# A change to a kernel

A Trainium2 kernel in Tile. Each change is traced through the code before it is run; then its result is given, and at the end why.

## The inputs

From the reference program:

~~~python
D_MODEL = 1024
BATCH = 1
SEQ = 1024
DEPTH = 1
GRID_W = 64
N_HEADS = 8
N_KV_HEADS = 2
HEAD_DIM = 64
ROPE_THETA = 10000.0
Q_BLOCK = 128
SSD_D_INNER = 1024
SSD_HEAD_DIM = 64
SSD_N_HEADS = SSD_D_INNER // SSD_HEAD_DIM
SSD_GROUPS = 2
SSD_HEADS_PER_GROUP = SSD_N_HEADS // SSD_GROUPS
SSD_D_STATE = 128
SSD_CONV_W = 5
SSD_CHUNK = 128
PEER_HEADS = 8
PEER_N_KEYS = 128
PEER_N_EXPERTS = PEER_N_KEYS * PEER_N_KEYS
PEER_D_QUERY = 256
PEER_D_HALF = PEER_D_QUERY // 2
PEER_TOPK = 16
PEER_TOKEN_BLOCK = 128
N_BRANCH = 2
EPS = 1e-6
ATT_Q_W = N_HEADS * HEAD_DIM
ATT_KV_W = N_KV_HEADS * HEAD_DIM
SSD_XBC_W = SSD_D_INNER + 2 * SSD_GROUPS * SSD_D_STATE
GATE_W = N_BRANCH * D_MODEL
IN_W = ATT_Q_W + 2 * ATT_KV_W + SSD_D_INNER + SSD_XBC_W + 2 * SSD_N_HEADS + GATE_W
kernel_name = 'hybrid_gqa_ssd_peer_encoder_block'
~~~

The reference program's inputs, by name, type and shape:

~~~text
x: float32 [1, 1024, 1024]
c: float32 [1, 1024]
ada_w: float32 [1, 1024, 6144]
ada_b: float32 [1, 6144]
norm1_w: float32 [1, 1024]
w_in: float32 [1, 1024, 5408]
q_gain: float32 [1, 64]
k_gain: float32 [1, 64]
conv_w: float32 [1, 5, 1536]
conv_b: float32 [1, 1536]
dt_bias_f: float32 [1, 16]
dt_bias_b: float32 [1, 16]
a_log_f: float32 [1, 16]
a_log_b: float32 [1, 16]
d_skip: float32 [1, 16]
ssd_norm_w: float32 [1, 1024]
w_attn_up: float32 [1, 512, 1024]
w_ssd_up: float32 [1, 1024, 1024]
w_out: float32 [1, 1024, 1024]
norm2_w: float32 [1, 1024]
peer_w_query: float32 [1, 1024, 2048]
peer_keys1: float32 [1, 8, 128, 128]
peer_keys2: float32 [1, 8, 128, 128]
peer_u: float32 [1, 16384, 1024]
peer_v: float32 [1, 16384, 1024]
final_norm_w: float32 [1024]
~~~

## The kernel

This version passes the check below. Parts that the changes do not touch are left out, as marked.

~~~python
from collections import deque
from contextlib import ExitStack
import numpy as np
import concourse.bass as bass
import concourse.tile as tile
from concourse import mybir
from concourse._compat import with_exitstack
F32 = mybir.dt.float32
FR = mybir.dt.float32r
BF = mybir.dt.bfloat16
I32 = mybir.dt.int32
U32 = mybir.dt.uint32
AF = mybir.ActivationFunctionType
OP = mybir.AluOpType
AX = mybir.AxisListType
# ... lines 16 to 31 stand in the diff
VG = 4
ROUTE = 2.3
QPOOL = 2
RSTEPS = 18
LEAD = 0.0
GTB = 1
PB = 7
NGA = 4
GB = 7
# ... lines 41 to 48 stand in the diff
SB = 3
NSTG = 2
WH = 2
WL = 2
VB = 3
M0 = 2
TBLK = max(w for w in range(4, 65, 4) if TA % w == 0)
C_ADAB, C_N1, C_N2, C_FN, C_SN, C_CW, C_CB, C_DS, C_QG, C_KG = 0, 48, 56, 64, 72, 80, 140, 152, 160, 161
N_COLS = 162
K_ID, K_SEL, K_ONE, K_FOLD, N_KA = 0, 128, 640, 768, 832
K_BSEL, K_QSEL, N_KN, K_HSEL, K_U, K_L, K_GT, K_LT, N_KB = 0, 32, 544, 544, 1568, 1696, 1824, 1952, 2080
K_IO, K_I50, N_KR = 0, 128, 178
PARKED = [c for c in range(128) if (c + 1) * NPARK // 128 > c * NPARK // 128]
PAIRS = [(a, b) for a in range(16) for b in range(16) if (a + 1) * (b + 1) <= 16]
LENS = [16 // (a + 1) for a in range(16)]
STARTS = [sum(LENS[:a]) for a in range(16)]
# ... lines 65 to 101 left out
def block(ctx, tc, A, out, dbg=None):
    nc = tc.nc
    dbg = dbg or {}
    V, ACT, PE, POOL = nc.vector, nc.scalar, nc.tensor, nc.gpsimd
# ... lines 106 to 109 left out
    def pool(name, side="left", space=None):
        kw = {"space": space} if space is not None else {"side": side}
# ... lines 112 to 130 left out
    sb_d = scratch([7, 128, D], "sb_d")
# ... lines 132 to 134 left out
    a_d = scratch([NPARK, 128, TA], "a_d")
    G_d = scratch([128, TA // TBLK, 128, TBLK], "G_d")
    h2t_d = scratch([NB, 128, D], "h2t_d")
# ... lines 138 to 145 left out
    def split(src, hi, lo, eng=None):
        ACT.copy(hi, src)
        (eng or POOL).tensor_tensor(lo, src, f32(hi), op=OP.subtract)
    wp = pool("wp")
    def weights(src, kd, eng=None):
        hi = wp.tile([128, 8, 128], FR, name="wh", bufs=WH)
        lo = wp.tile([128, 8, 128], FR, name="wl", bufs=WL)
        for k in range(0, kd, 4):
            raw = wp.tile([128, 4, 128], F32, name="wr", bufs=WR)
# ... lines 155 to 157 left out
    def mm3(o, w, x, first, last):
        (wh, wl), (xh, xl) = w, x
        PE.matmul(o, lhsT=wh, rhs=xh, start=first, stop=False)
        PE.matmul(o, lhsT=wh, rhs=xl, start=False, stop=False)
        PE.matmul(o, lhsT=wl, rhs=xh, start=False, stop=last)
    def sums(sq, acc, n, first, last, sel=None):
        q = n // 4
        for i in range(4):
            PE.matmul(acc[32 * i:32 * i + 32, :q], lhsT=one[:, 0:32] if sel is None else sel,
                      rhs=sq[:, i * q:(i + 1) * q], start=first, stop=last)
    def rstd(p, acc, n, scale, bufs=1):
        q = n // 4
        t, r, w = (p.tile([128, q], F32, name=f"rstd{i}_{q}", bufs=bufs) for i in range(3))
        V.tensor_scalar(t, acc[:, :q], scale, EPS, op0=OP.mult, op1=OP.add)
        ACT.activation(r, t, AF.Sqrt)
        V.reciprocal(r, r)
        for _ in range(2):
            V.tensor_tensor(w, r, r, op=OP.mult)
            V.scalar_tensor_tensor(w, w, -0.5, t, op0=OP.mult, op1=OP.mult)
            V.scalar_tensor_tensor(r, w, 1.5, r, op0=OP.add, op1=OP.mult)
        return r
    def rbcast(o, rs, n, sel=None):
        q = n // 4
        w = n if n <= 512 else n // 2
        for i in range(4):
            s, at = divmod(i * q, w)
            dst = o[:, s, at:at + q] if n > 512 else o[:, at:at + q]
            PE.matmul(dst, lhsT=(ka[:, K_SEL + 128 * i:K_SEL + 128 * (i + 1)] if sel is None else sel[:, 128 * i:128 * (i + 1)]),
                      rhs=rs, start=True, stop=True, skip_group_check=True)
        return o if n > 512 else o[:, :n]
# ... lines 188 to 190 left out
    def P1():
        return psA.tile([128, 512], F32, name="pb", bufs=2)
# ... lines 193 to 196 left out
    def ada(i0, i1, new, cs):
        for i in range(i0, i1):
            at = new()
            nc.sync.dma_start(at, A["adaT"][i])
            V.scalar_tensor_tensor(at, at, 1.0, cs, op0=OP.mult, op1=OP.mult, accum_out=mod[:, i:i + 1])
        V.tensor_add(mod[:, i0:i1], mod[:, i0:i1], cols[:, C_ADAB + i0:C_ADAB + i1])
    def condition(cs):
        nc.sync.dma_start(cs, A["cv"].to_broadcast([128, D]))
        ACT.activation(cs, cs, AF.Silu)
        return cs
    def at_tile():
        return p0.tile([128, D], F32, name="at", bufs=NAT)
    done = manual("DVE", "Pool", "Activation")
    cs = condition(p0.tile([128, D], F32, name="cs"))
    def shift_scale(m):
        ada(m, m + 1, at_tile, cs)
        ada(8 + m, 9 + m, at_tile, cs)
        V.scalar_tensor_tensor(A1[:, m:m + 1], mod[:, 8 + m:9 + m], 1.0, cols[:, C_N1 + m:C_N1 + m + 1], op0=OP.add, op1=OP.mult)
# ... lines 215 to 220 left out
    acc = P1()
    for m in range(8):
        sq = p0.tile([128, S], F32, name="sq", bufs=2)
        ACT.activation(sq, xt[:, m], AF.Square)
        sums(sq, acc, S, m == 0, m == 7)
    raws = [p0.tile([128, 8, 128], F32, name="w3r", bufs=2) for _ in range(2)]
    for m, raw in zip(FIRST[1:], raws):
        nc.sync.dma_start(raw, A["wi"][m])
    r = rstd(p0, acc, S, 1.0 / D)
# ... lines 230 to 233 left out
    rb = p0.tile([128, S], F32, name="rb")
    ACT.copy(v2(rb), rbcast(P2(), r, S))
    O3 = [P2() for _ in FIRST]
    for m in range(8):
        (POOL if m > 1 else V).tensor_tensor(xt[:, m], xt[:, m], rb, op=OP.mult)
    for m in range(8):
# ... lines 240 to 242 left out
        for (wh, wl), o in zip(W3, O3):
            for j in range(2):
                js = slice(j * 512, (j + 1) * 512)
                mm3(o[:, j], (wh[:, m], wl[:, m]), (hh[:, m, js], hl[:, m, js]), m == 0, m == 7)
# ... lines 247 to 250 left out
    def w_in(m, dest):
        wh, wl = weights(A["wi"][m], 8)
        for j in range(2):
            o = dest(j)
            for kd in range(8):
                js = slice(j * 512, (j + 1) * 512)
                mm3(o, (wh[:, kd], wl[:, kd]), (hh[:, kd, js], hl[:, kd, js]), kd == 0, kd == 7)
# ... lines 258 to 270 left out
    def raw_tile(m):
        raw = pr.tile([128, S], F32, name="raw", bufs=5)
        o = P2()
        for j, oj in w_in(m, lambda j: o[:, j]):
            ACT.copy(raw[:, j * 512:(j + 1) * 512], oj)
        return raw
    def norms(m, raw):
        sq = pr.tile([128, S], F32, name="sq")
        ACT.activation(sq, raw, AF.Square)
        acc = P1()
        sums(sq, acc, S, True, True, kb[:, K_BSEL:K_BSEL + 32])
        return m, raw, rstd(pr, acc, S, 1.0 / 64, 3)
    def values_of(raw):
        o = P2()
        for b in range(8):
            PE.transpose(o[:, b // 4, (b % 4) * 128:(b % 4 + 1) * 128], raw[:, b * 128:(b + 1) * 128], ident)
        ov = o.rearrange("p s (b k d) -> p (s b) k d", b=4, k=2)
        ACT.copy(vs[:, :, :, 0, :], ov)
        V.tensor_tensor(vs[:, :, :, 1, :], ov, f32(vs)[:, :, :, 0, :], op=OP.subtract)
    def heads(m, raw, r):
        rb = rbcast(P2(), r, S, kb[:, K_QSEL:K_QSEL + 512])
        g = cols[:, C_KG:C_KG + 1] if m == 4 else cols[:, C_QG:C_QG + 1]
        V.scalar_tensor_tensor(v2(raw), v2(raw), g, rb, op0=OP.mult, op1=OP.mult)
# ... lines 294 to 296 left out
        V.tensor_tensor(sw, sw, sin, op=OP.mult)
        V.tensor_tensor(raw, raw, sw, op=OP.add)
        dump("qk", m, raw)
        a, b = raw[0:64], raw[64:128]
        if m < 4:
            e, f = qs[2 * m], qs[2 * m + 1]
            ACT.copy(e[0:64], a)
            V.tensor_tensor(e[64:128], a, f32(e)[0:64], op=OP.subtract)
            ACT.copy(f[64:128], b)
            V.tensor_tensor(f[0:64], b, f32(f)[64:128], op=OP.subtract)
        else:
            for g, src in ((0, a), (1, b)):
                own = f32(kh[g])[g * 64:g * 64 + 64]
                for s in range(2):
                    ACT.copy(kh[g][s * 64:s * 64 + 64], src)
# ... lines 312 to 314 left out
    for m, o in zip(FIRST, O3):
        raw = pr.tile([128, S], F32, name="raw", bufs=5)
        ACT.copy(v2(raw), o)
# ... lines 318 to 324 left out
    last = raw_tile(5)
# ... lines 326 to 328 left out
    values_of(last)
# ... lines 330 to 339 left out
    def conv_tiles():
        for m in (8, 9, 10, 11, 12, 0, 1, 2, 3, 4, 5, 6, 7):
            if m == 12:
                for j, o in w_in(18, lambda j: psB.tile([128, 512], F32, name="w", bufs=1)):
                    ACT.copy(dr[:, j * 512:(j + 1) * 512], o[0:32])
# ... lines 345 to 349 left out
            for j, o in w_in(6 + m, lambda j: psB.tile([128, 512], F32, name="w", bufs=1)):
                ACT.copy(pad[:, 2 + j * 512:2 + (j + 1) * 512], o)
            cv = pc.tile([128, S], F32, name="cv", bufs=2)
            for k in range(5):
# ... lines 354 to 356 left out
                else:
                    V.scalar_tensor_tensor(cv, pad[:, k:k + S], w, cv, op0=OP.mult, op1=OP.add)
# ... lines 359 to 361 left out
            V.scalar_tensor_tensor(cv, th, 1.0, cv, op0=OP.add, op1=OP.mult)
            nc.sync.dma_start(xs_d[:, m], cv)
            yield
    def probabilities(g, qb):
        for r in range(4):
            h = 4 * g + r
            o = psB.tile([128, 2, 512], F32, name="s", bufs=2)
            for j in range(2):
                for i, kk in enumerate((kh[g], kl[g])):
                    PE.matmul(o[:, j], lhsT=qs[h][:, qb * 128:(qb + 1) * 128], rhs=kk[:, j * 512:(j + 1) * 512],
                              start=(i == 0), stop=(i == 1))
            st = pt.tile([128, 4], F32, name="st", bufs=6)
            V.tensor_reduce(st[:, 0:1], o, axis=AX.XY, op=OP.max)
            V.tensor_scalar(st[:, 1:2], st[:, 0:1], -0.125, None, op0=OP.mult)
            p = pt.tile([128, S], F32, name="p", bufs=PB)
            ACT.activation(v2(p), o, AF.Exp, bias=st[:, 1:2], scale=0.125, accum_out=st[:, 2:3])
            V.reciprocal(st[:, 3:4], st[:, 2:3])
            V.tensor_scalar(p, p, st[:, 3:4], None, op0=OP.mult)
            yield p
    def values(g, qb, P):
        oo = psB.tile([128, 512], F32, name="oo")
        def halves_of(sb):
            tp = psB.tile([128, 512], F32, name="tp", bufs=2)
            for r in range(4):
                PE.transpose(tp[:, r * 128:(r + 1) * 128], P[r][:, sb * 128:(sb + 1) * 128], ident)
# ... lines 387 to 391 left out
        for sb in range(8):
            (th, tl), ahead = ahead, halves_of(sb + 1) if sb < 7 else None
            w = vs[:, sb, g].rearrange("p a d -> p (a d)")
            PE.matmul(oo, lhsT=w, rhs=th, start=(sb == 0), stop=False)
            PE.matmul(oo, lhsT=w, rhs=tl, start=False, stop=(sb == 7))
# ... lines 397 to 399 left out
        at = pt.tile([128, 2, 128], F32, name="at")
# ... lines 401 to 427 left out
    for _ in vals:
        pass
    for _ in conv:
# ... lines 431 to 461 left out
    def fill():
        for m in range(24 - NGA):
            for j, o in w_in(19 + m, lambda j: W1()):
                t = ss.tile([128, 512], F32, name="zg", bufs=2)
                js = slice(j * 512, (j + 1) * 512)
# ... lines 467 to 478 left out
        for m in range(4):
            for j in range(2):
                js = slice(j * 512, (j + 1) * 512)
                t = p.tile([128, 512], F32, name="gt", bufs=3)
                nc.sync.dma_start(t, att_d[:, m, js])
                split(t, am[:, m, js], am[:, 4 + m, js], V)
        for m in range(8):
            wh, wl = weights(A["wau"][m], 4)
            part1.append(p.tile([128, S], F32, name="mh", bufs=8))
            for j in range(2):
                js = slice(j * 512, (j + 1) * 512)
                gt = p.tile([128, 512], F32, name="gt", bufs=3)
# ... lines 491 to 501 left out
        for _ in range(min(k, steps - KEEP)):
            steps -= 1
            next(filler, None)
    def discretize():
# ... lines 506 to 515 left out
        V.tensor_scalar(s_, e_, 2.0, None, op0=OP.add)
        V.reciprocal(s_, s_)
        V.tensor_tensor(s_, s_, e_, op=OP.mult)
        V.tensor_tensor(q_, s_, s_, op=OP.mult)
        V.tensor_scalar(p_, q_, 1.0 / 17, None, op0=OP.mult)
        for k in (15, 13, 11, 9, 7, 5, 3):
            V.scalar_tensor_tensor(p_, p_, 1.0 / k, q_, op0=OP.add, op1=OP.mult)
        V.scalar_tensor_tensor(p_, p_, 1.0, s_, op0=OP.add, op1=OP.mult)
        V.tensor_scalar(vv, vv, 0.0, None, op0=OP.max)
        V.scalar_tensor_tensor(dt, p_, 2.0, vv, op0=OP.mult, op1=OP.add)
# ... lines 526 to 529 left out
        dump("dt", slice(None), dt)
# ... lines 531 to 533 left out
        PE.matmul(o[:, 0, :256], lhsT=mGT, rhs=af, start=True, stop=True)
        PE.matmul(o[:, 1, :256], lhsT=mLT, rhs=af, start=True, stop=True)
# ... lines 536 to 538 left out
        V.tensor_tensor(dd, dd, dt, op=OP.mult)
        o = C1()
        PE.matmul(o[:, :256], lhsT=one, rhs=af, start=True, stop=True)
        ACT.activation(tot.rearrange("p c h -> p (c h)"), o[:, :256], AF.Exp)
        ACT.copy(mr[:, 0], mGT)
        ACT.copy(mr[:, 1], mLT)
    def tokens(c):
        cl = slice(c * 128, (c + 1) * 128)
# ... lines 547 to 549 left out
        for m in range(8):
            PE.transpose(o[:, m // 4, (m % 4) * 128:(m % 4 + 1) * 128], xc[:, m], ident)
        xk = ss.tile([128, D], F32, name="xk")
        ACT.copy(v2(xk), o)
        return xc, xk
    def states(c, d, xc, xk):
        o = C1()
        for g in range(2):
            PE.transpose(o[:, g * 128:(g + 1) * 128], xc[:, 8 + g], ident)
        bk = ss.tile([128, 256], F32, name="bk")
        ACT.copy(bk, o[:, :256])
        xd = ss.tile([128, D], F32, name="xd")
# ... lines 562 to 564 left out
        for g in range(2):
            PE.matmul(o[:, g], lhsT=bk[:, g * 128:(g + 1) * 128], rhs=xd[:, g * 512:(g + 1) * 512], start=True, stop=True)
        return o
    def advance(src, o, c, d):
        dst = ss.tile([128, D], F32, name="St", bufs=2)
        if src is None:
            ACT.copy(v2(dst), o)
            return dst
        t = ss.tile([128, D], F32, name="adv")
        V.tensor_tensor(t.rearrange("p (h d) -> p h d", h=16), src.rearrange("p (h d) -> p h d", h=16),
                        tot[:, c, 16 * d:16 * d + 16].unsqueeze(2).to_broadcast([128, 16, 64]), op=OP.mult)
        V.tensor_tensor(v2(dst), o, v2(t), op=OP.add)
        return dst
    def outputs(c, xc, xk, Sf):
        o = C1()
        for g in range(2):
            PE.matmul(o[:, g * 128:(g + 1) * 128], lhsT=xc[:, 8 + g], rhs=xc[:, 10 + g], start=True, stop=True,
                      skip_group_check=True)
# ... lines 583 to 587 left out
        for d, msk in ((0, mU), (1, mL)):
            PE.matmul(o[0:16, d * 128:(d + 1) * 128], lhsT=av[:, c, 16 * d:16 * d + 16], rhs=msk, start=True, stop=True,
                      skip_group_check=True)
# ... lines 591 to 593 left out
        if c < 7:
            Sb = ss.tile([128, D], F32, name="Sb")
            nc.sync.dma_start(Sb, sb_d[c])
        dirs = [d for d in range(2) if (Sf, Sb)[d] is not None]
        ds = slice(dirs[0], dirs[-1] + 1)
        for g in range(2):
            R = []
# ... lines 601 to 608 left out
            for j in range(2):
                for i, (w, r) in enumerate(R):
                    PE.matmul(o[:, j], lhsT=w, rhs=r[:, 4 * j:4 * j + 4], start=(i == 0), stop=(i == 3))
# ... lines 612 to 616 left out
            for r in range(8):
                V.scalar_tensor_tensor(M[:, r], cb[:, 0, g], dt[:, c, 8 * g + r:8 * g + r + 1], M[:, r],
                                       op0=OP.mult, op1=OP.add)
            V.tensor_tensor(M, M, E, op=OP.mult)
            y = C1()
            for r in range(8):
                h = 8 * g + r
                PE.matmul(y[64 * (r % 2):64 * (r % 2) + 64, (r // 2) * 128:(r // 2 + 1) * 128],
                          lhsT=xk[:, h * 64:(h + 1) * 64], rhs=M[:, r], start=True, stop=True, skip_group_check=True)
            od = C2()
            for d in dirs:
                for j in range(4):
                    PE.matmul(od[:, d, j * 128:(j + 1) * 128],
                              lhsT=kb[0:16, K_HSEL + 128 * (4 * g + j):K_HSEL + 128 * (4 * g + j + 1)],
                              rhs=dec[:, d], start=True, stop=True, skip_group_check=True)
            de = ss.tile([128, 2, 512], F32, name="de", bufs=2)
            ACT.copy(de[:, ds], od[:, ds])
            of = C2()
            for d in dirs:
                st = (Sf, Sb)[d]
                for j in range(4):
                    hs = slice((8 * g + 2 * j) * 64, (8 * g + 2 * j + 2) * 64)
                    PE.matmul(of[:, d, j * 128:(j + 1) * 128], lhsT=st[:, hs], rhs=xc[:, 10 + g],
                              start=True, stop=True, skip_group_check=True)
            V.tensor_tensor(de[:, ds], of[:, ds], de[:, ds], op=OP.mult)
            yt = ss.tile([128, 4, 128], F32, name="yt", bufs=2)
            ytf = yt.rearrange("p a l -> p (a l)")
            V.tensor_tensor(ytf, y, de[:, dirs[0]], op=OP.add)
            if len(dirs) == 2:
                V.tensor_tensor(ytf, ytf, de[:, 1], op=OP.add)
            for j in range(4):
                m = 4 * g + j
                V.scalar_tensor_tensor(yt[:, j], xc[:, m], cols[:, C_DS + m:C_DS + m + 1], yt[:, j], op0=OP.mult, op1=OP.add)
# ... lines 650 to 654 left out
            if g == 0:
                oq = C1()
                qr = slice(32 * (c // 2), 32 * (c // 2) + 32)
            for j in range(4):
                PE.matmul(oq[qr, :128], lhsT=one[:, 0:32], rhs=zt[:, j], start=(g == 0 and j == 0),
                          stop=(g == 1 and j == 3))
            step(FSTEP)
        ACT.copy(ysum[qr, (c % 2) * 128:(c % 2) * 128 + 128], oq[qr, :128])
    def cl_(c):
        return slice(c * 128, (c + 1) * 128)
# ... lines 665 to 683 left out
    def P1():
        return psD.tile([128, 512], F32, name="pb", bufs=4)
    def flat(ap):
        return ap.rearrange("p s w -> p (s w)")
    spare.append(P1)
    r = rstd(dtp, ysum, S, 1.0 / D)
    for _ in range(KEEP // 2):
        next(filler, None)
    rb = flat(rbcast(P2(), r, S))
# ... lines 693 to 697 left out
    bx = bp.tile([128, NB, 128], F32, name="bx")
    bidx = bp.tile([128, NB, 128], I32, name="bidx")
    bg = bp.tile([128, NB, 128], F32, name="bg")
# ... lines 701 to 704 left out
    def firsts(nm, dt):
        return [la.tile([128, TQ], dt, name="b" + nm, bufs=8) for _ in range(8)]
    def others(nm, dt):
        return [hx.tile([128, TA], dt, name="a" + nm, bufs=8) for _ in range(8)]
    def halves(nm, dt):
        return list(zip(firsts(nm, dt), others(nm, dt)))
    def part(x, m, t0, n):
        return x[m][0][:, t0:t0 + n] if t0 + n <= TQ else x[m][1][:, t0 - TB:t0 - TB + n]
    def long(name, bufs=2):
        return (lt if name == "t" else lg).tile([128, S], F32, name=name, bufs=bufs)
    def spread(t, hi, lo, m):
        for t0, n in ((0, TQ), (TQ, S - TQ)):
            split(t[:, t0:t0 + n], part(hi, m, t0, n), part(lo, m, t0, n), None if t0 else V)
    def product(w, xh, xl, consume):
        wh, wl = w
        for t0, n in CUTS:
            o = P1()[:, :n]
            for kd in range(8):
                mm3(o, (wh[:, kd], wl[:, kd]), (part(xh, kd, t0, n), part(xl, kd, t0, n)), kd == 0, kd == 7)
            consume(t0, n, o)
    yy = halves("h", F32)
    for m in range(8):
        for t0, n in ((0, TQ), (TQ, S - TQ)):
            nc.sync.dma_start(part(yy, m, t0, n), y_d[:, m, t0:t0 + n])
    yh, yl = halves("h", FR), halves("l", FR)
    for m in range(8):
        t = long("t")
        for t0, n in ((0, TQ), (TQ, S - TQ)):
            V.scalar_tensor_tensor(t[:, t0:t0 + n], part(yy, m, t0, n), cols[:, C_SN + m:C_SN + m + 1], rb[:, t0:t0 + n],
# ... lines 734 to 736 left out
    for _ in filler:
        pass
    ada(16, 48, lambda: long("sq"), condition(long("t")))
    V.scalar_tensor_tensor(A2, mod[:, 32:40], 1.0, cols[:, C_N2:C_N2 + 8], op0=OP.add, op1=OP.mult)
    dump("mod", slice(None), mod)
    def side(k):
        return lg.tile([128, (TQ, TA)[k]], F32, name=f"gt{k}", bufs=2)
    ml = la1.tile([128, 8, S], FR, name="am")
    mh = []
    for m in range(8):
        gts = [side(0)[:, :TQ], side(1)[:, :S - TQ]]
        for gt, c0 in zip(gts, (0, TQ)):
# ... lines 749 to 751 left out
        def gate(t0, n, o):
            c0 = TQ if t0 else 0
            gt = gts[t0 > 0]
            c = slice(c0, c0 + gt.shape[-1])
            V.tensor_tensor(gt[:, t0 - c0:t0 - c0 + n], o, gt[:, t0 - c0:t0 - c0 + n], op=OP.mult)
            if t0 + n == c.stop:
                V.tensor_tensor(gt, gt, part1[m][:, c], op=OP.add)
                split(gt, mh[m][:, c], ml[:, m, c])
                dump("merged", (m, slice(None), c), gt)
        product(weights(A["wsu"][m], 8), yh, yl, gate)
    x1 = halves("h", F32)
    squares = {}
    def total(lo, acc):
        if lo in squares:
            m, sq = squares.pop(lo)
            sums(sq, acc, sq.shape[-1], m == 0, m == 7)
    def mixed_out(cuts, acc):
        lo, hi = cuts[0][0], sum(cuts[-1])
        W, O = {}, {}
        def begin(m):
            W[m] = weights(A["wo"][m], 8)
            O[m] = [P1()[:, :n] for _, n in cuts]
        def onto(m, kds):
            wh, wl = W[m]
            for (t0, n), o in zip(cuts, O[m]):
                for kd in kds:
                    mm3(o, (wh[:, kd], wl[:, kd]), (mh[kd][:, t0:t0 + n], ml[:, kd, t0:t0 + n]), kd == 0, kd == 7)
        early = 2 if lo == 0 else 0
        for m in range(early):
            begin(m)
            onto(m, range(7))
        for m in range(8):
            xt = side(int(lo > 0))
            nc.sync.dma_start(xt[:, :hi - lo], A["xT"][:, m, lo:hi])
            if m >= early:
                begin(m)
            onto(m, range(7 if m < early else 0, 8))
            total(lo, acc)
            sq = long("sq")
            for (t0, n), o in zip(cuts, O[m]):
                V.scalar_tensor_tensor(part(x1, m, t0, n), o, mod[:, 16 + m:17 + m], xt[:, t0 - lo:t0 - lo + n],
                                       op0=OP.mult, op1=OP.add)
            new = TQ if lo else 0
            nc.sync.dma_start(x1_d[:, m, new:hi], part(x1, m, new, hi - new))
            ACT.activation(sq[:, lo:hi], part(x1, m, lo, hi - lo), AF.Square)
            squares[lo] = m, sq[:, lo:hi]
            yield
    def normed(cuts, acc):
        lo, hi = cuts[0][0], sum(cuts[-1])
        n = hi - lo
        total(lo, acc)
        r = rstd(lt, acc, n, 1.0 / D)
        yield
        rb = rbcast(P1() if n <= 512 else P2(), r, n)
        rbs = [rb] if n <= 512 else [rb[:, j, :n // 2] for j in range(2)]
        yield
        for m in range(8):
            t = long("t")
            for (t0, n), rb in zip(cuts, rbs):
                V.scalar_tensor_tensor(t[:, t0:t0 + n], part(x1, m, t0, n), A2[:, m:m + 1], rb, op0=OP.mult, op1=OP.mult)
            h = t[:, lo:hi]
            ACT.activation(h, h, AF.Identity, bias=mod[:, 24 + m:25 + m], scale=1.0)
            split(h, part(xh, m, lo, hi - lo), part(xl, m, lo, hi - lo))
            if lo == 0:
                o = P1()
                for b in range(NB):
                    PE.transpose(o[:, b * 128:b * 128 + 128], t[:, b * 128:b * 128 + 128], ident)
                hc = lg.tile([128, NB, 128], F32, name="hc", bufs=2)
                ACT.copy(hc, o[:, :NB * 128].rearrange("p (b c) -> p b c", b=NB))
                nc.sync.dma_start(h2t_d[:, :, m * 128:m * 128 + 128].rearrange("b p c -> p b c"), hc)
            dump("h2", (m, slice(None), slice(lo, hi)), h)
            yield
    ends = CUTS[:1], CUTS[1:]
    accs = P1(), P1()
    for _ in mixed_out(ends[0], accs[0]):
# ... lines 827 to 829 left out
    for m, _ in enumerate(mixed_out(ends[1], accs[1])):
        next(norm, None)
        if m > 1:
            next(norm, None)
    for _ in norm:
# ... lines 835 to 837 left out
    rt = pool("rt", "right")
    kr = rt.tile([128, N_KR], F32, name="kr")
# ... lines 840 to 844 left out
    h2h, h2l = ([x[m][1] for m in range(8)] for x in (xh, xl))
    ip = pool("ip", "right")
    bw = pool("bw", "right")
    best = [bw.tile([128, 4, 2, 8, 16], F32, name="best", bufs=2) for _ in range(2)]
    where = [bw.tile([128, 4, 2, 8, 16], U32, name="where", bufs=2) for _ in range(2)]
    sp = pool("sp", "right")
    keys = sp.tile([128, 16, 128], F32, name="keys")
    nc.sync.dma_start(keys, A["keys"])
    def query(w, q, cuts):
        wh, wl = w
        for t0, n in cuts:
            o = P1()[:, :n]
            for kd in range(8):
                mm3(o, (wh[:, kd], wl[:, kd]), (part(xh, kd, t0, n), part(xl, kd, t0, n)), kd == 0, kd == 7)
            ACT.copy(q[:, t0:t0 + n], o)
            yield n * 24 * 4.2e-4
# ... lines 861 to 870 stand in the diff
        t = sp.tile([128, 128], F32, name="st", bufs=2)
        v, w = best[b // 4][:, b % 4, x, h], where[b // 4][:, b % 4, x, h]
        V.max(v[:, 0:8], s)
        V.match_replace(t, v[:, 0:8], s, NEG)
        V.max(v[:, 8:16], t)
        V.max_index(w[:, 0:8], v[:, 0:8], s)
        V.max_index(w[:, 8:16], v[:, 8:16], t)
    def new_q():
        return sp.tile([128, S], F32, name="q", bufs=2)
    norm = normed(ends[1], accs[1])
    next(norm)
    for m in range(16):
        q = new_q()
        for _ in query(weights(A["wq"][m], 8), q, CUTS[:1]):
            pass
        if m % 2 or not m:
            next(norm)
        s = score(m, q, range(NB))
        for b in range(NB):
            top(m, s[:, b], b)
    psD.release()
    psE = pool("psE", space=PSUM)
    def P1():
        return psE.tile([128, 512], F32, name="pb", bufs=6)
    def wide():
        return psE.tile([128, 2, 512], F32, name="gx")
    routed = {}
    ready = []
    def route(blk):
        def T(shape, name, dt=F32, bufs=1):
            return rd.tile(shape, dt, name=name, bufs=bufs)
        v = best[blk // 4][:, blk % 4]
        fi = T([128, 2, 8, 16], "rf")
        V.tensor_copy(fi, where[blk // 4][:, blk % 4])
        V.tensor_scalar(fi[:, 0], fi[:, 0], 128.0, None, op0=OP.mult)
        cand = T([128, 8, NCAND], "rc")
        cidx = T([128, 8, NCAND], "rx")
        for a in list(range(5)) + [5, 8]:
# ... lines 909 to 911 left out
            for src, dst in ((v, cand), (fi, cidx)):
                if nb > 1:
                    V.tensor_tensor(dst[:, :, s0:s0 + na * nb].rearrange("p h (a b) -> p h a b", a=na),
                                    src[:, 0, :, a:a + na].unsqueeze(3).to_broadcast([128, 8, na, nb]),
                                    src[:, 1, :, 0:nb].unsqueeze(2).to_broadcast([128, 8, na, nb]), op=OP.add)
                else:
                    V.tensor_tensor(dst[:, :, s0:s0 + na], src[:, 0, :, a:a + na],
                                    src[:, 1, :, 0:1].to_broadcast([128, 8, na]), op=OP.add)
        yield
        sc = T([128, 8, 16], "rs")
        pos = T([128, 8, 16], "rp", U32)
        for h in range(8):
            tmp = T([128, NCAND], "ru", bufs=2)
# ... lines 925 to 932 left out
        pf = T([128, 8, 16], "rq")
        V.tensor_copy(pf, pos)
        ex = T([128, 8, 16], "re")
        g = T([128, 8, 16], "rg")
# ... lines 937 to 939 left out
        def picked(h):
            V.tensor_reduce(ex[:, h], oh.pop(h), axis=AX.X, op=OP.add)
        for h in range(8):
            oh[h] = T([128, 16, NCAND], "ro", bufs=2)
# ... lines 944 to 951 left out
        sm = T([128, 8, 2], "rm")
        V.tensor_reduce(sm[:, :, 0:1], g, axis=AX.X, op=OP.add)
# ... lines 954 to 958 left out
        if blk < NB:
# ... lines 960 to 965 left out
        ei = T([128, 3, 128], "ri3", I32)
# ... lines 967 to 969 left out
        ef = T([128, 3, 128], "rif", bufs=2)
# ... lines 971 to 974 left out
    def across(ef):
        o = P1()
        for i in range(3):
            PE.transpose(o[:, i * 128:(i + 1) * 128], ef[:, i], ident)
        ig = ip.tile([128, 3, 128], F32, name="rig", bufs=NT - TB // 128)
        ACT.copy(ig.rearrange("p a b -> p (a b)"), o[:, :384])
        return ig
    def final(p, src, t0, n, x1):
        tl = slice(t0, t0 + n)
        nc.sync.dma_start(x1, x1_d[:, :, tl])
        acc = P1()
        for m in range(8):
            V.scalar_tensor_tensor(x1[:, m], src[m // 4][:, m % 4], mod[:, 40 + m:41 + m], x1[:, m], op0=OP.mult, op1=OP.add)
            sq = p.tile([128, n], F32, name="fsq", bufs=2)
            ACT.activation(sq, x1[:, m], AF.Square)
            sums(sq, acc, n, m == 0, m == 7)
        yield "v"
        r = rstd(p, acc, n, 1.0 / D)
        yield "v"
        rb = rbcast(P1(), r, n)
        for m in range(8):
            V.scalar_tensor_tensor(x1[:, m], x1[:, m], cols[:, C_FN + m:C_FN + m + 1], rb, op0=OP.mult, op1=OP.mult)
        nc.sync.dma_start(out[:, :, tl], x1)
    def fetched():
        zb = [rt.tile([128, 4, 160], F32, name=f"zb{i}") for i in range(2)]
# ... lines 1000 to 1002 left out
        def rows(tab, idx):
            r = rt.tile([128, D], F32, name="br", bufs=NROW)
            POOL.indirect_dma_start(out=r, out_offset=None, in_=A[tab],
                                    in_offset=bass.IndirectOffsetOnAxis(ap=idx, axis=0))
            return r
        def drain(keep):
            while sum(n for n, _ in ahead) > keep:
                yield from ahead.pop(0)[1]()
        for b in range(NB):
            assert b in ready
# ... lines 1013 to 1019 stand in the diff
                hrow.append(wide())
                ACT.copy(hrow[0], v2(st))
                return
                yield
            def dot(s, r, a=a, hrow=hrow):
                V.scalar_tensor_tensor(v2(r), v2(r), 1.0, hrow[0], op0=OP.mult, op1=OP.mult, accum_out=a[:, s:s + 1])
                return
                yield
            def flipped(b=b, ixt=ixt):
                o = P1()
                PE.transpose(o[:, :128], bx[:, b], ident)
                V.tensor_copy(ixt, o[:, :128])
            def weights_of(b=b, a=a, aT=aT):
                ACT.activation(a, a, AF.Gelu_apprx_tanh)
                V.tensor_tensor(a, a, bg[:, b], op=OP.mult)
                yield "u"
                o = P1()
                PE.transpose(o[:, :128], a, ident)
                ACT.copy(aT, o[:, :128])
            ahead.append((0, begin))
            for s in range(128):
                r = rows("u", bidx[:, b, s:s + 1])
                ahead.append((1, lambda s=s, r=r, dot=dot: dot(s, r)))
                yield from drain(NROW - 1)
# ... lines 1044 to 1047 left out
            acc = []
            def add(i, R, aT=aT, acc=acc):
                if not acc:
                    acc.append(wide())
                z = zb[i // VG % 2]
                if i % VG == 0:
                    ACT.copy(z[:, :, 31:31 + 32 * VG:32], aT.rearrange("p (g i) -> p g i", g=4)[:, :, i:i + VG])
                at = 31 + 32 * (i % VG) - i
                for h in range(2):
                    for g in range(4):
                        PE.matmul(acc[0][32 * g:32 * g + 32, h], lhsT=z[:, g, at:at + 32], rhs=R[g][:, h * 512:(h + 1) * 512],
                                  start=(i == 0), stop=(i == 31))
# ... lines 1060 to 1072 stand in the diff
                R = []
                for g in range(4):
                    R.append(rows("v", ixt[:, 32 * g + i:32 * g + i + 1]))
                    yield from drain(NROW - 2 - g)
                    yield "v"
                ahead.append((4, lambda i=i, R=R, add=add: add(i, R)))
            ahead.append((0, finish))
        yield from drain(0)
        while ahead:
# ... lines 1082 to 1084 left out
    gone = 0
    def step_fetch():
        nonlocal gone
        gone += 1
        return next(fetch, None)
    def pump(k):
        nonlocal credit
        credit += k
        while credit >= 1:
            credit -= 1
            step_fetch()
# ... lines 1096 to 1099 left out
    order = PARKED + [c for c in range(128) if c not in PARKED]
    sources = [x for m in range(16) for x in (A["wq"][m], A["uT"][order[m]])] + [A["uT"][c] for c in order[16:]]
    sources = iter(sources)
    loaded = deque()
    halves_by = None
    def load():
        src = next(sources, None)
        if src is not None:
            loaded.append(weights(src, 8, halves_by))
    load()
# ... lines 1110 to 1122 stand in the diff
        for i, c in enumerate(PARKED):
            for a in hidden_parts(c):
                if a is not None:
                    nc.sync.dma_start(a_d[i], a)
                yield
    park = parking()
    def quad(ig, t):
        x = gp.tile([128, 2, 4, 128], F32, name="quad", bufs=GB)
        V.tensor_tensor(x, iota.unsqueeze(1).unsqueeze(1).to_broadcast([128, 2, 4, 128]),
# ... lines 1132 to 1135 left out
            for j in range(4):
                ACT.activation(x[:, 1, j], x[:, 1, j], AF.Identity, scale=ig[:, 2, t + j:t + j + 1])
        return x
    def place(stg, q, x):
        o = P1()
        ov = o.rearrange("p (i t) -> p i t", t=4)
        for j in range(4):
            PE.matmul(ov[:, :, j], lhsT=x[:, 1, j], rhs=x[:, 0, j], start=True, stop=True, skip_group_check=True)
        w = 128 // NSTG
# ... lines 1145 to 1172 stand in the diff
            for _ in route(blk):
                yield
            early = 1
    rest = range(NB, NT)
    tops = deque()
    rout = route_first()
    done = manual("PE", "DVE", "Pool")
# ... lines 1180 to 1191 stand in the diff
            q = new_q()
# ... lines 1193 to 1198 stand in the diff
            tops.extend((m - 1, s[:, i], b) for i, b in enumerate(rest))
# ... lines 1200 to 1213 stand in the diff
    halves_by = RSPLIT
    for blk in rest:
        steps = 0
        for _ in route(blk):
            run(iter(()), ROUTE)
            hide(0.0, LEAD)
            steps += 1
            if steps == 5 and blk > b0:
                crossed[blk - 1] = across(routed.pop(blk - 1))
    halves_by = None
    hide(0.0, 4 * part_us)
# ... lines 1225 to 1230 left out
    def placed():
        nonlocal stg
        t, x = made.pop(0)
        if t % TBLK == 0:
            stg = [gp.tile([128, 128 // NSTG, TBLK], F32, name="stg", bufs=NSTG + 1) for _ in range(NSTG)]
        place(stg, t % TBLK // 4, x)
        if (t + 4) % TBLK == 0:
            w = 128 // NSTG
            for u in range(NSTG):
                nc.sync.dma_start(G_d[:, t // TBLK, w * u:w * u + w], stg[u])
    made = []
# ... lines 1242 to 1248 stand in the diff
        else:
            hide(0.0)
    while made:
        placed()
    done()
    gp.release()
    ip.release()
    d2 = pool("d2")
# ... lines 1257 to 1274 stand in the diff
        nc.sync.dma_start(a, a_d[PARKED.index(c)])
        return a
    def weigh(c, a, gt):
        av_ = a.rearrange("p (b t) -> p b t", t=TBLK)
        V.tensor_tensor(av_, av_, gt, op=OP.mult)
        wh = d2.tile([128, TA], FR, name="Wh", bufs=EG + 1)
        wl = d2.tile([128, TA], FR, name="Wl", bufs=EG + 1)
        split(a, wh, wl, V)
        W[c] = (wh, wl)
    T = {}
    def vtab(c, u):
        raw = d2.tile([128, 4, 128], F32, name="vr", bufs=VB)
        nc.sync.dma_start(raw, A["v"][128 * c:128 * (c + 1), 512 * u:512 * u + 512].rearrange("p (a b) -> p a b", a=4))
        hi = d2.tile([128, 4, 128], FR, name=f"vh{u}", bufs=EG)
# ... lines 1289 to 1307 stand in the diff
    done = manual("DVE", "Pool")
    def places(grp):
        gt = d2.tile([128, TA // TBLK, EG, TBLK], F32, name="gt", bufs=GTB)
        nc.sync.dma_start(gt[:, :, :len(grp)], G_d[:, :, grp[0]:grp[-1] + 1])
# ... lines 1312 to 1327 stand in the diff
        def w0():
            weigh(c0, a0, gt[:, :, todo[0]])
        if gi == 0:
            w0()
        else:
            during = {M0: w0}
            for k, c in enumerate(grp):
                during[4 + k] = lambda c=c: vtab(c, 0)
            mixed(groups[gi - 1], during=during)
        jobs.extend(lambda c=c: vtab(c, 1) for c in grp)
        for k in todo[1:]:
            c = grp[k]
            if c in PARKED:
                weigh(c, parked(c), gt[:, :, k])
# ... lines 1342 to 1370 stand in the diff
    dn.release()
    hx.release()
    bp.release()
    wp.release()
    psE.release()
_INS = ["xT", "cv", "adaT", "wi", "wau", "wsu", "wo", "wq", "keys", "u", "uT", "v", "cols", "rows", "ka", "kb", "kr", "rope"]
def lay_out(x, c, ada_w, ada_b, norm1_w, w_in, q_gain, k_gain, conv_w, conv_b, dt_bias_f, dt_bias_b, a_log_f, a_log_b,
            d_skip, ssd_norm_w, w_attn_up, w_ssd_up, w_out, norm2_w, peer_w_query, peer_keys1, peer_keys2, peer_u, peer_v,
# ... lines 1379 to 1382 left out
    def col(a):
        return a.reshape(-1, 128).T
    w = w_in[0]
    wi = np.concatenate([w[:, :768], w[:, 1792:3328], w[:, 3328:3360], np.zeros((D, 96), np.float32), w[:, 768:1792],
                         w[:, 3360:]], axis=1)
    cols = np.concatenate([
        col(ada_b[0]), col(norm1_w[0]), col(norm2_w[0]), col(final_norm_w), col(ssd_norm_w[0]),
        conv_w[0].T.reshape(12, 128, 5).transpose(1, 0, 2).reshape(128, 60), col(conv_b[0]),
        col(np.repeat(d_skip[0], 64)), col(np.tile(q_gain[0], 2)), col(np.tile(k_gain[0], 2))], axis=1)
    rows = np.concatenate([dt_bias_f[0], dt_bias_b[0], a_log_f[0], a_log_b[0]])[None, :]
    keys = np.stack([peer_keys1[0], peer_keys2[0]], axis=1).reshape(16, 128, 128).transpose(2, 0, 1)
    return {
        "xT": x[0].T.reshape(8, 128, S).transpose(1, 0, 2), "cv": c, "adaT": ada_w[0].T.reshape(48, 128, D),
        "wi": tiles(wi), "wau": tiles(w_attn_up[0]).reshape(8, 128, 4, 128), "wsu": tiles(w_ssd_up[0]),
        "wo": tiles(w_out[0]), "wq": tiles(peer_w_query[0]), "keys": keys, "u": peer_u[0],
# ... lines 1398 to 1401 left out
def build(nc, arrays, out, dbg=None):
    A = {}
    for n in _INS:
        a = arrays[n]
        A[n] = nc.dram_tensor(n, a.shape, mybir.dt.from_np(a.dtype), kind="ExternalInput").ap()
# ... lines 1407 to 1411 left out
def kernel(**inputs):
    import concourse.bacc as bacc
    from concourse.bass_utils import run_bass_kernel_spmd
    arrays = prepare(inputs)
    nc = bacc.Bacc("TRN2", target_bir_lowering=False, num_devices=1)
    out = nc.dram_tensor("out", (128, 8, S), F32, kind="ExternalOutput").ap()
# ... lines 1418 to 1420 left out
    return np.ascontiguousarray(o.transpose(2, 1, 0).reshape(1, S, D))
~~~

## The check

Each version is built for the chip and then run in the instruction-level simulator with its race detector on. The run must end, and the outputs must be finite and agree with the reference within bounds. A version can fail by a data race, a semaphore race, a deadlock, NaN or inf, wrong values, a read of memory that it has not written, or a refusal by the build. The simulator fills memory that was never written with NaN and refuses most reads of bytes that still belong to an earlier tile. Tile gives a tile its slot at its first write; tiles of one tag take their slots in the order in which the code first writes them, while other ready work may be reordered; a deadlock over slots is found when the kernel is built.

## Change 1, to the kernel above

~~~diff
--- before.py
+++ after.py
@@ -16,16 +16,18 @@
 PSUM = bass.MemoryType.PSUM
 D = 1024
 S = 1024
-TB = 512
+TB = 384
 NT = S // 128
 NB = -(-TB // 128)
 TA = S - TB
 TQ = NB * 128
-CUTS = [(0, TQ), (TQ, S - TQ)]
+NJ = -(-TA // 512)
+W2 = TA // NJ
+CUTS = [(0, TQ)] + [(TQ + j * W2, W2) for j in range(NJ)]
 EPS = 1e-6
 NEG = -3.0e38
-EG = 4
-NPARK = 96
+EG = 3
+NPARK = 72
 BSTEP = 3
 FSTEP = 2
 NROW = 9
@@ -41,8 +43,8 @@
 RDVE = 1
 HOLD = 8
 NAT = 8
-URATE = 1.8
-VRATE = 0.75
+DGET = 1.6
+DLOAD = 1.6
 WR = 3
 NW = 1
 KEEP = 4
@@ -861,10 +863,12 @@
     def score(m, q, blks):
         n = len(blks)
         s = sp.tile([128, n, 128], F32, name="s", bufs=SB)
-        o = P1().rearrange("p (b k) -> p b k", b=4)
-        for i, b in enumerate(blks):
-            PE.matmul(o[:, i], lhsT=q[:, b * 128:(b + 1) * 128], rhs=keys[:, m], start=True, stop=True, skip_group_check=True)
-        ACT.copy(s, o[:, :n])
+        for i0 in range(0, n, 4):
+            o = P1().rearrange("p (b k) -> p b k", b=4)
+            some = blks[i0:i0 + 4]
+            for i, b in enumerate(some):
+                PE.matmul(o[:, i], lhsT=q[:, b * 128:(b + 1) * 128], rhs=keys[:, m], start=True, stop=True, skip_group_check=True)
+            ACT.copy(s[:, i0:i0 + len(some)], o[:, :len(some)])
         return s
     def top(m, s, b):
         h, x = divmod(m, 2)
@@ -1013,7 +1017,7 @@
             a = rt.tile([128, 128], F32, name="ba", bufs=2)
             ixt = rt.tile([128, 128], I32, name="ixt", bufs=2)
             aT = rt.tile([128, 128], F32, name="aT")
-            st = rt.tile([128, D], F32, name="bacc", bufs=2)
+            st = rt.tile([128, D], F32, name="br", bufs=NROW)
             nc.sync.dma_start(st, h2t_d[b])
             hrow = []
             def begin(st=st, hrow=hrow):
@@ -1060,13 +1064,13 @@
                 return
                 yield
             def finish(b=b, acc=acc):
-                s = rt.tile([128, D], F32, name="bacc", bufs=2)
+                s = rt.tile([128, D], F32, name="br", bufs=NROW)
                 ACT.copy(v2(s), acc[0])
                 yield "v"
                 o = [P1().rearrange("p (m t) -> p m t", m=4) for _ in range(2)]
                 for m in range(8):
                     PE.transpose(o[m // 4][:, m % 4], s[:, m * 128:(m + 1) * 128], ident)
-                x1 = rt.tile([128, 8, 128], F32, name="bacc", bufs=2)
+                x1 = rt.tile([128, 8, 128], F32, name="br", bufs=NROW)
                 yield "v"
                 yield from final(rt, o, b * 128, 128, x1)
             for i in range(32):
@@ -1110,13 +1114,16 @@
     load()
     def hidden_parts(c):
         uh, ul = loaded.popleft()
-        o = P1()[:, :TA]
+        o = [P1()[:, :W2] for _ in range(NJ)]
         for kd in range(8):
-            mm3(o, (uh[:, kd], ul[:, kd]), (h2h[kd], h2l[kd]), kd == 0, kd == 7)
+            for j in range(NJ):
+                js = slice(j * W2, (j + 1) * W2)
+                mm3(o[j], (uh[:, kd], ul[:, kd]), (h2h[kd][:, js], h2l[kd][:, js]), kd == 0, kd == 7)
             if kd % 2 and kd < 7:
                 yield None
         a = dn.tile([128, TA], F32, name="a", bufs=2)
-        ACT.activation(a, o, AF.Gelu_apprx_tanh)
+        for j in range(NJ):
+            ACT.activation(a[:, j * W2:(j + 1) * W2], o[j], AF.Gelu_apprx_tanh)
         load()
         yield a
     def parking():
@@ -1145,28 +1152,40 @@
         for k in range(NSTG):
             ACT.copy(stg[k][:, :, q * 4:q * 4 + 4], ov[:, w * k:w * k + w])
     part_us = 6 * TA * 4.5e-4
-    at_pe = at_dve = owed = 0.0
-    kind = "u"
+    park_dma = (DLOAD + TA * 2.5e-3 / 1.6 * DLOAD / 1.6) / 4
+    at_pe = at_dve = at_dma = 0.0
     parks = early = 0
-    def gathers(us):
-        nonlocal at_dve, owed, kind
-        owed += us * (URATE if kind == "u" else VRATE) * early
-        while owed >= 1:
-            owed -= 1
-            kind = step_fetch() or kind
-            at_dve += 1.25 if kind == "u" else 0.1
+    def feed():
+        nonlocal at_pe, at_dve, at_dma
+        if not early:
+            at_dma = max(at_pe, at_dve)
+        while at_dma < max(at_pe, at_dve):
+            kind = step_fetch()
+            if kind is None:
+                at_dma = 1e9
+                break
+            at_dma += DGET
+            if kind == "u":
+                at_dve += 1.25
+            else:
+                at_pe += 0.46
     def run(job, us):
         nonlocal at_dve
         next(job, None)
         at_dve += us
-        gathers(us)
+        feed()
+    def parked_part():
+        nonlocal parks, at_pe, at_dma
+        parks += 1
+        at_pe += part_us
+        at_dma += park_dma
+        next(park, None)
     def hide(us, lead=0.0):
-        nonlocal at_pe, at_dve, parks
+        nonlocal at_pe
         at_pe += us
         while at_pe < at_dve + lead and parks < 4 * NPARK - HOLD:
-            parks += 1
-            at_pe += part_us
-            next(park, None)
+            parked_part()
+        feed()
     def route_first():
         nonlocal early
         for blk in range(NB):
@@ -1180,12 +1199,16 @@
     def follow(us):
         nonlocal at_pe
         at_pe += us
+        feed()
         while at_dve < at_pe:
             if tops:
                 top(*tops.popleft())
-                run(iter(()), 1.05)
+                run(iter(()), 1.4)
             if at_dve < at_pe:
-                run(rout, ROUTE)
+                if next(rout, 0) == 0:
+                    run(iter(()), at_pe - at_dve)
+                else:
+                    run(iter(()), ROUTE)
     q0 = None
     for m in range(17):
         if m < 16:
@@ -1193,6 +1216,7 @@
             for us in query(loaded.popleft(), q, CUTS[1:]):
                 follow(us)
             load()
+            at_dma += DLOAD
         if q0 is not None:
             s = score(m - 1, q0, rest)
             follow(0.22 * len(rest))
@@ -1200,14 +1224,15 @@
         q0 = q
         if m < 16:
             for _ in range(4):
-                parks += 1
-                next(park, None)
-                follow(part_us)
+                parked_part()
+                follow(0.0)
     while tops:
         top(*tops.popleft())
-        run(iter(()), 1.05)
+        run(iter(()), 1.4)
+        hide(0.0)
     for _ in rout:
         run(iter(()), ROUTE)
+        hide(0.0)
     sp.release()
     b0 = TB // 128
     crossed = {}
@@ -1242,7 +1267,8 @@
     for t in range(TB, S, 4):
         blk = t // 128
         made.append((t - TB, quad(crossed[blk], t % 128)))
-        run(iter(()), 1.14)
+        run(iter(()), 1.4)
+        at_dma += 0.8
         if len(made) == GB:
             placed()
             hide(0.9)
@@ -1257,18 +1283,24 @@
     acc = d2.tile([128, 8, TA], F32, name="acc")
     groups = [range(i, min(i + EG, 128)) for i in range(0, 128, EG)]
     MIX = 3 * EG * TA * 4.5e-4
+    at_pe = max(at_pe, at_dve)
+    at_dve = 0.0
+    load_dma = TA * 2.5e-3 / 1.6 * DLOAD / 1.6
     W = {}
     def turns(grp):
         full = [k for k in range(len(grp)) if grp[k] not in PARKED]
         return full[:1] + [k for k in range(len(grp)) if grp[k] in PARKED] + full[1:]
     jobs = []
-    def tick(us):
+    def tick(us, dma=0.0):
+        nonlocal at_pe, at_dma
         if jobs:
             jobs.pop(0)()
-        pump(us * rate)
+        at_pe += us
+        at_dma += dma
+        feed()
     def hidden(c):
         for a in hidden_parts(c):
-            tick(part_us)
+            tick(part_us, DLOAD / 4)
         return a
     def parked(c):
         a = dn.tile([128, TA], F32, name="a", bufs=2)
@@ -1289,19 +1321,24 @@
         lo = d2.tile([128, 4, 128], FR, name=f"vl{u}", bufs=EG)
         split(raw, hi, lo, V)
         T[c, u] = (hi, lo)
-    def mixed(grp, during={}, after=None):
+        nonlocal at_dma
+        at_dma += DLOAD / 2
+    def mixed(grp, halves=(range(NJ),), during={}, after=None):
         seq = [grp[i] for i in turns(grp)]
-        for m in range(8):
-            o = P1()[:, :TA]
-            for n, c in enumerate(seq):
-                vh, vl = T[c, m // 4]
-                mm3(o, (vh[:, m % 4], vl[:, m % 4]), W[c], n == 0, n == len(grp) - 1)
-            if after is not None:
-                after(m, o)
-            elif grp is groups[0]:
-                ACT.copy(acc[:, m], o)
-            else:
-                V.tensor_tensor(acc[:, m], acc[:, m], o, op=OP.add)
+        for hv, m in [(hv, m) for hv in halves for m in range(8)]:
+            for j in hv:
+                js = slice(j * W2, (j + 1) * W2)
+                o = P1()[:, :W2]
+                for n, c in enumerate(seq):
+                    wh, wl = W[c]
+                    vh, vl = T[c, m // 4]
+                    mm3(o, (vh[:, m % 4], vl[:, m % 4]), (wh[:, js], wl[:, js]), n == 0, n == len(grp) - 1)
+                if after is not None:
+                    after(m, j, js, o)
+                elif grp is groups[0]:
+                    ACT.copy(acc[:, m, js], o)
+                else:
+                    V.tensor_tensor(acc[:, m, js], acc[:, m, js], o, op=OP.add)
             if m in during:
                 during[m]()
             tick(MIX)
@@ -1312,16 +1349,16 @@
         return gt
     gt = places(groups[0])
     parks = 4 * NPARK - parks
-    left = NB * 256 + 24 - gone
-    rate = 1.03 * left / (part_us * (parks + 4 * (128 - NPARK)) + MIX * 8 * (len(groups) - 1))
-    print("fetches before the dense part", gone, "left", left, "rate", rate, "parks", parks)
+    at_dma += load_dma * EG
+    print("fetches before the dense part", gone, "of", NB * 256, "parks left", parks, "clocks", at_pe, at_dma)
     for i, _ in enumerate(park):
-        pump(part_us * rate)
+        tick(part_us, park_dma)
         if parks - 1 - i in groups[0]:
             vtab(parks - 1 - i, 0)
     for gi, grp in enumerate(groups):
         if gi:
             gt = places(grp)
+            at_dma += load_dma * (len(grp) + sum(c in PARKED for c in grp))
         todo = turns(grp)
         c0 = grp[todo[0]]
         a0 = parked(c0) if c0 in PARKED else hidden(c0)
@@ -1342,29 +1379,34 @@
                 tick(0)
             else:
                 weigh(c, hidden(c), gt[:, :, k])
+        if gi % 6 == 5:
+            print("group", gi, "gone", gone, at_pe, at_dma)
     while jobs:
         tick(0)
+    print("left at the end", NB * 256 - gone)
     pump(10 ** 4)
     done()
     for m in range(8):
         x1 = rt.tile([128, TA], F32, name="br", bufs=NROW)
         nc.sync.dma_start(x1, x1_d[:, m, TB:])
         V.scalar_tensor_tensor(acc[:, m], acc[:, m], mod[:, 40 + m:41 + m], x1, op0=OP.mult, op1=OP.add)
-    total = P1()
-    def last(m, o):
-        x = acc[:, m]
+    total = [P1(), None]
+    def last(m, j, js, o):
+        x = acc[:, m, js]
         V.scalar_tensor_tensor(x, o, mod[:, 40 + m:41 + m], x, op0=OP.mult, op1=OP.add)
-        sq = rt.tile([128, TA], F32, name="br", bufs=NROW)
+        sq = rt.tile([128, W2], F32, name="br", bufs=NROW)
         ACT.activation(sq, x, AF.Square)
-        sums(sq, total, TA, m == 0, m == 7)
+        if m == 0 and j:
+            total[1] = P1()
+        sums(sq, total[j], W2, m == 0, m == 7)
         if m == 7:
-            rb = rbcast(P1(), rstd(rt, total, TA, 1.0 / D), TA)
+            rb = rbcast(P1(), rstd(rt, total[j], W2, 1.0 / D), W2)
             for k in range(8):
-                x = acc[:, k]
+                x = acc[:, k, js]
                 V.scalar_tensor_tensor(x, x, cols[:, C_FN + k:C_FN + k + 1], rb, op0=OP.mult, op1=OP.mult)
                 if k % 2:
-                    nc.sync.dma_start(out[:, k - 1:k + 1, TB:], acc[:, k - 1:k + 1])
-    mixed(groups[-1], after=last)
+                    nc.sync.dma_start(out[:, k - 1:k + 1, TB + j * W2:TB + (j + 1) * W2], acc[:, k - 1:k + 1, js])
+    mixed(groups[-1], [(j,) for j in range(NJ)], after=last)
     dump("acc", slice(None), acc)
     rt.release()
     d2.release()
~~~

### Trace

1. Hunks in order.
 - Constants: TB 512→384, so NT = 8, NB = 3, TA = 640, TQ = 384, NJ = 2, W2 = 320, CUTS = [(0,384),(384,320),(704,320)]. EG 4→3, NPARK 96→72. URATE and VRATE give way to DGET and DLOAD.
 - `score`: one `P1` bank per four blocks.
 - `fetched`: `st`, `s` and `x1` move from tag "bacc" (2 slots) to tag "br" (NROW = 9 slots), which the gathered rows use.
 - `hidden_parts`: two banks of 320 columns.
 - Pacing: `feed`, `run`, `hide`, `follow` and `parked_part` with three clocks (`at_pe`, `at_dve`, `at_dma`); `top` and quad costs.
 - Dense part: `tick`, `vtab`, `mixed` over halves, `at_dma` bookkeeping.
 - Tail: `total` becomes two banks, `last` takes j and js, output DMA by halves.

2. Shapes. TBLK is the largest multiple of 4 up to 64 that divides 640, which is 64, so TA // TBLK = 10. `part(x, m, 384, 320)`: 704 > 384, so index [1] at 384 − 384 = 0; for t0 = 704 the slice is 320:640. In `gate`, c0 = 384 for both later cuts and c.stop = 1024 is reached only by the cut at 704. Each matmul writes at most 384 fp32 columns, within the 512 columns that the Trainium skill's PSUM page allows one output. Shapes close.

3. `normed(ends[1], accs[1])` now has n = 640. q = 160; `sums` fills four 32-partition strips of 160 columns. `rbcast` with n > 512 takes `P2()`, w = 320; i = 0..3 gives (s, at) = (0,0), (0,160), (1,0), (1,160). `rbs` reads `rb[:, j, :320]`, the columns written. This closes.

4. PSUM holders in `mixed_out(ends[1])`: `accs[1]`, the `rb` of the other norm, and two `O[m]` tiles fill the four "pb" slots. The norm's transpose bank is written after the `yield`, when both `O[m]` tiles already have their readers traced, so a slot comes free. `score` with n = 5 writes `o[:, 0:4]`, then `o[:, 0:1]` of a second bank, copied to `s[:, 0:4]` and `s[:, 4:5]`. These close.

5. The "br" merge. Question: can st, s and x1 share the nine slots with the gathers? Block b's v phase, trip by trip: `ahead` holds two adds of 4 (sum 8). At g = 0 `drain(7)` pops one, leaving 4; g = 1, 2, 3 keep 4 under 6, 5, 4; the append makes 8. The last trip, i = 31, therefore ends with [add 4, add 4], and then `ahead.append((0, finish))` follows. Eight rows are live. `yield from drain(0)` stands at the level of `for b`, so it runs only after the last block. Nothing printed drains between blocks.

6. Start of block b+1. `nc.sync.dma_start(st, h2t_d[b])` takes the ninth "br" slot, and `ahead.append((0, begin))` follows. At s = 0, `rows("u", ...)` writes u0, a tenth tile. Is that already a deadlock? The adds that free the v rows are traced after u0, but they are PE work that needs no "br" slot; `acc[0]` already exists. They can be scheduled while the gather waits. This point closes: u0 gets a slot once add 30 has run.

7. Continue by hand. After u0 the sum is 9 > 8, so the first add is popped (sum 5). u1, u2, u3 bring 8. u4 brings 9 and the second add is popped (sum 5). u5, u6, u7 bring 8. u8 brings 9, and `drain(8)` now pops `finish` (n = 0), whose first lines are `s = rt.tile([128, D], F32, name="br", bufs=NROW)` and `ACT.copy(v2(s), acc[0])`. In first-write order on "br" the tiles are st, u0, u1, ..., u8, s. Ten tiles precede s, and the tag has nine slots. With all v rows released, st and u0..u7 fill the nine; u8 waits, and s waits behind u8.

8. Who can free one of those nine? st is read by `begin`: `hrow.append(wide())` and `ACT.copy(hrow[0], v2(st))`. Each u row is read by `dot`, which reads `hrow[0]`. All nine releases thus need the new `hrow[0]` tile to be written.

9. Where does `hrow[0]` live? `wide()` is `psE.tile([128, 2, 512], F32, name="gx")`, 4 KiB per partition, two banks. The same pool has `name="pb", bufs=6` of one bank each. The Trainium skill's PSUM page gives eight 2 KiB banks per partition, so 6 + 2 = 8 leaves exactly one "gx" slot; a second would need ten banks. First-write order on "gx" is hrow of b, acc of b, hrow of b+1.

10. The "gx" slot is held by acc of block b until its last reader is done, and that reader is `ACT.copy(v2(s), acc[0])` in `finish`. That instruction is the first write of s, so it needs a "br" slot. The cycle: s needs a release among st, u0..u7; those need `hrow[0]`; `hrow[0]` needs the "gx" slot; that slot needs the copy into s. Reordering other work cannot break it, since u0..u8 come before s in the tag's order.

11. Does the count disagree with the code before the change? There, s took the second slot of "bacc" beside st, while u0..u8 filled all nine "br" slots. The copy into s could run, "gx" came free, `begin` and the dots followed, and x1 took the slot st gave up. That separate pair of slots carried the handover, and the merge removes it without lowering `drain(NROW - 1)`.

12. Is a block boundary certain to occur? NB = 3, so blocks 0→1 and 1→2 are both crossed; if pacing leaves fetches over, `pump(10 ** 4)` traces them all before the tail. The pacing only shifts where the instructions fall among other engines' work, not the order within "br". Lines 1044 to 1047 lie between the u and v phases and cannot alter the boundary count.

13. Remaining places. The loop in `follow` ends: `next(rout, 0) == 0` holds only on exhaustion, since `route` yields None, and then `run` lifts at_dve to at_pe. `nonlocal at_dma` late in `vtab` precedes its only use there. `mixed` over halves for the last group runs j = 0 for all m, then j = 1, and `total[1]` is taken at m == 0 of the second half. `sq` of 320 columns under "br" is legal after the fetch. 128 // 3 gives 43 groups, the last with two chunks; `mixed` uses `len(grp) - 1`. The SBUF total cannot be formed from the printed lines; d2's `acc` grows by 4 KiB, while dropping "bacc" frees 8 KiB.

14. Weighing. The shape changes close. The slot cycle of steps 7 to 10 is present on every schedule and would be met while slots are assigned, before any simulation. The forecast is a deadlock over the slots of "br" and "gx" at the boundary between two gather blocks, reported by the build.

Verdict before the run: it deadlocks (chance of passing: 4 in 100).

### Result

The version deadlocked.

~~~text
DeadlockException: Deadlock detected!
Tile vr_21944 (needed by I-21945, InstDMACopy from kernel.py::1319) is waiting for a slot of tag 'vr' (without tag= or offset=, a tile's tag is its name) of pool 'd2' (bufs=3); all of that tag's slots are held by vr_21798, vr_21816, vr_21853.
Tile gt_22040 (needed by I-22041, InstDMACopy from kernel.py::1348) is waiting for a slot of tag 'gt' (without tag= or offset=, a tile's tag is its name) of pool 'd2' (bufs=1); all of that tag's slots are held by gt_20715.
Tile gx_21532 (needed by I-21533, InstTensorCopy from kernel.py::1025) is waiting for a slot of tag 'gx' (without tag= or offset=, a tile's tag is its name) of pool 'psE' (bufs=1); all of that tag's slots are held by gx_15942.
Tile br_21367 (needed by I-21370, InstDMACopy from kernel.py::1009) is waiting for a slot of tag 'br' (without tag= or offset=, a tile's tag is its name) of pool 'rt' (bufs=9); all of that tag's slots are held by br_21125, br_21127, br_21153, br_21181, br_21211, br_21241, br_21265, br_21309, br_21325.
Tile wr_21604 (needed by I-21605, InstDMACopy from kernel.py::157) is waiting for a slot of tag 'wr' (without tag= or offset=, a tile's tag is its name) of pool 'wp' (bufs=3); all of that tag's slots are held by wr_21509, wr_21513, wr_21600.
Tile wh_21598 (needed by I-21602, InstTensorCopy from kernel.py::149) is waiting for a slot of tag 'wh' (without tag= or offset=, a tile's tag is its name) of pool 'wp' (bufs=2); all of that tag's slots are held by wh_21356, wh_21507.
If the tiles on a line above must be live at the same time, raise bufs= for their tag or give some of them another tag.
  line 1460, in kernel: build(nc, arrays, out)
  line 1449, in build: with tile.TileContext(nc) as tc:
~~~

## Trying a fix

Steps 7 to 10 found it. The nine holders from br_21125 to br_21325 are st and u0 to u7; br_21367 is u8. gx_21532 is `hrow[0]`, held out by `acc`, gx_15942. The repair must trace `finish` before the next block's rows; `drain(0)` alone never pops a trailing zero entry.

~~~diff
--- before.py
+++ after.py
@@ -1081,5 +1081,6 @@
                     yield "v"
                 ahead.append((4, lambda i=i, R=R, add=add: add(i, R)))
-            ahead.append((0, finish))
+            yield from drain(0)
+            yield from finish()
         yield from drain(0)
         while ahead:
~~~

The last two adds, then s and x1, now precede st and u0 in the order of "br", so the copy that frees "gx" waits on no later row. Block 0 already shows that st can share the nine slots with the first rows. No tile or space is added. The open risks are "pb", where two banks of `hidden_parts`, two of `finish` and one of `final` make five of six, and later faults that the deadlock hid. Chance of passing: 82 in 100.

The patched version passed the check.

The run confirms that tracing `finish` before the next block's `st` breaks the cycle, and no later fault was hidden. It does not confirm the count of five "pb" banks, and the patched version was not run on a chip. Nor was this the only possible repair, as "must" above has it: a tag for `s` apart from the gathered rows, as before the change, also keeps the copy that frees "gx" from waiting on them. The patch cures the fault for the check. It gives up queuing the next block's `st` and first rows ahead of the last adds. The `while ahead:` loop after the blocks now finds nothing queued.

## Why change 1 failed

The rule is Tile's: slots of one tag go in first-write order, so no reordering of ready work could put `s` ahead of the rows written before it. The build found the cycle while it assigned slots.

Before the change, the two slots of "bacc" held `st` and `s` apart from the gathered rows. The copy out of `acc[0]` therefore never queued behind a gather, and "gx" came free for `begin`.

On a chip. The build stops while the instructions are being ordered, so no program exists and nothing reaches a chip.

The trace in hindsight. The forecast was right, by the right cause. Steps 7 to 10 decided it.

Step 2, "Each matmul writes at most 384 fp32 columns": `add` writes 512 per matmul, `R[g][:, h * 512:(h + 1) * 512]`, still one bank.

Step 13, "128 // 3 gives 43 groups": 128 // 3 is 42, remainder 2; the `range` with step `EG` makes 43 groups.

Step 12 rested on left-out lines in saying those between the u and v phases "cannot alter the boundary count", though the message agrees with the count. Step 4 also leans on left-out norm calls; the patched version leaves that code unchanged, and its pass bears out that its slots close.

Step 11, "x1 took the slot st gave up", is not established: `s` also gives up its slot, after the eight transposes that come before `x1` in `finish`.

To carry over. When a tile is moved to a tag that a prefetch loop fills, count the tiles of that tag first written before it, and check that freeing one of them does not need the very instruction that writes it, including through another tag whose slots are all held.
